# A change to a kernel

A Trainium2 kernel in raw Bass. Each change is traced through the code before it is run; then its result is given, and at the end why.

## The inputs

From the reference program:

~~~python
D_MODEL = 1024
BATCH = 1
SEQ = 512
DEPTH = 2
EPS = 1e-6
NEG_INF = -1e30
FORCE = 1e4
HEAD_DIM = 64
D_MIX = D_MODEL
GDN_HEADS = D_MIX // 4 // HEAD_DIM
GDN_WIDTH = GDN_HEADS * HEAD_DIM
GDN_CONV = 4
GDN_CHUNK = 64
NSA_HEADS = D_MIX // 2 // HEAD_DIM
NSA_WIDTH = NSA_HEADS * HEAD_DIM
NSA_KV_HEADS = 2
NSA_GROUP = NSA_HEADS // NSA_KV_HEADS
NSA_KV_WIDTH = NSA_KV_HEADS * HEAD_DIM
CMP_STRIDE = 16
CMP_LEN = 2 * CMP_STRIDE
SLC_BLOCK = 64
N_SELECT = 16
WINDOW = 512
Q_BLOCK = 128
CONV_WIDTH = D_MIX - GDN_WIDTH - NSA_WIDTH
CONV_GROUPS = 4
CONV_K = 3
ROPE_THETA = 500000.0
ROT_DIM = HEAD_DIM // 4
D_FF = ((8 * D_MODEL + 3 * 256 - 1) // (3 * 256)) * 256
IN_SIZES = (GDN_WIDTH, GDN_WIDTH, GDN_WIDTH, GDN_WIDTH, GDN_HEADS, GDN_HEADS,
            NSA_WIDTH, NSA_KV_WIDTH, NSA_KV_WIDTH, NSA_KV_WIDTH, NSA_KV_WIDTH, NSA_KV_WIDTH, NSA_KV_WIDTH,
            3 * NSA_HEADS, CONV_WIDTH, CONV_WIDTH, CONV_WIDTH)
D_IN = sum(IN_SIZES)
def setup_inputs(seed: int = 0) -> dict:
    key = jax.random.key(seed)
    ks = jax.random.split(key, 20)
    f32 = jnp.float32
    nrm = lambda k, shp, sc: jax.random.normal(k, shp, f32) * sc
    gain = lambda k, shp: 1.0 + 0.02 * jax.random.normal(k, shp, f32)
    dt = jnp.exp(jax.random.uniform(ks[5], (DEPTH, GDN_HEADS), f32) * (jnp.log(0.1) - jnp.log(0.001)) + jnp.log(0.001))
    return {
        "x": nrm(ks[0], (BATCH, SEQ, D_MODEL), 1.0),
        "positions": jnp.tile(jnp.arange(SEQ, dtype=jnp.int32)[None, :], (BATCH, 1)),
        "attn_norm": gain(ks[1], (DEPTH, D_MODEL)),
        "w_in": nrm(ks[2], (DEPTH, D_MODEL, D_IN), D_MODEL ** -0.5),
        "gdn_conv_w": nrm(ks[3], (DEPTH, GDN_CONV, 3 * GDN_WIDTH), GDN_CONV ** -0.5),
        "gdn_a_log": jnp.log(jax.random.uniform(ks[4], (DEPTH, GDN_HEADS), f32, 1.0, 16.0)),
        "gdn_dt_bias": dt + jnp.log(-jnp.expm1(-dt)),
        "gdn_norm": gain(ks[6], (DEPTH, HEAD_DIM)),
        "nsa_q_norm": gain(ks[7], (DEPTH, HEAD_DIM)),
        "nsa_k_norm": gain(ks[8], (DEPTH, 3, HEAD_DIM)),
        "nsa_cmp_pe": nrm(ks[9], (DEPTH, 2, CMP_LEN, HEAD_DIM), 0.1),
        "nsa_cmp_w1": nrm(ks[10], (DEPTH, 2, CMP_LEN * HEAD_DIM, HEAD_DIM), (CMP_LEN * HEAD_DIM) ** -0.5),
        "nsa_cmp_w2": nrm(ks[11], (DEPTH, 2, HEAD_DIM, HEAD_DIM), HEAD_DIM ** -0.5),
        "conv_w": nrm(ks[12], (DEPTH, CONV_K, CONV_WIDTH), CONV_K ** -0.5),
        "w_out": nrm(ks[13], (DEPTH, D_MIX, D_MODEL), D_MIX ** -0.5),
        "ffn_norm": gain(ks[14], (DEPTH, D_MODEL)),
        "w_gate_up": nrm(ks[15], (DEPTH, D_MODEL, 2 * D_FF), D_MODEL ** -0.5),
        "w_down": nrm(ks[16], (DEPTH, D_FF, D_MODEL), D_FF ** -0.5),
    }
def setup_inputs(seed=0):
    import zlib
    import numpy as np
    out = dict(_drawn_inputs(seed))
    spreads = {}
    factors = {'gdn_norm': 6.793, 'nsa_q_norm': 8.0, 'nsa_k_norm': 8.0, 'ffn_norm': 2.808}
    for name, (base, spread) in spreads.items():
        noise = np.random.default_rng([zlib.crc32(name.encode()), seed]).standard_normal(out[name].shape)
        drawn = base * np.exp(spread * noise) if base else spread * noise
        out[name] = __import__('jax').numpy.asarray(drawn.astype(out[name].dtype))
    for name, factor in factors.items():
        out[name] = (out[name] * factor).astype(out[name].dtype)
    return out
~~~

## The kernel

This version passes the check below. Parts that the changes do not touch are left out, as marked.

~~~python
from collections import namedtuple
from contextlib import ExitStack
import numpy as np
import concourse.bass as bass
from concourse import mybir
F32 = mybir.dt.float32
F32R = mybir.dt.float32r
BF16 = mybir.dt.bfloat16
I32 = mybir.dt.int32
ALU = mybir.AluOpType
ACT = mybir.ActivationFunctionType
AX = mybir.AxisListType.X
P = 128
EPS = 1e-6
NEG = -1e30
HEAD = 64
CMP_STRIDE, CMP_LEN = 16, 32
ROPE_THETA = 500000.0
ROT = HEAD // 4
HALF = ROT // 2
SLOT = 288
N_PARAMS = 16
N_PLAIN = 3
N_TSLOTS = 5
T_ORDER = ("T1", "T2", "T4", "T3")
T_READY = (2, 3, 3, 4)
LAG_TRANSPOSE, LAG_PV = 3, 6
N_SLOTS = 24
CMP_SLOTS = (8, 9)
RECUR_SLOTS = (3, 6, 10, 12)
EVACUATE_FIRST = (3, 5, 14)
OG_SLOT = 13
OUT_SLOTS = (22, 23)
RSQRT_SEED = 1597463007.0
Params = namedtuple("Params", "an fn cw scw alog dtb gng qg kg pe_c w2c")
class Semaphores(dict):
    def __init__(self, nc, ctx):
        self.nc, self.ctx = nc, ctx
    def __missing__(self, name):
        self[name] = self.ctx.enter_context(self.nc.semaphore(name))
        return self[name]
    def at(self, name, value, layer):
        return self[name], layer * PER_LAYER.get(name, 0) + value
PER_LAYER = {
    "A": 4, "Dm": 32, "Lmask": 1, "PcT": 2, "TD": 128, "a_hi": 22, "a_lo": 22, "cadd": 4, "cexp": 1,
    "cfac": 1, "cmax": 1, "cmem": 1, "cmp": 3, "cmp_hid": 1, "cmp_kn": 1, "cmp_th": 1, "cmp_u": 1, "cmx": 1,
    "conv": 6, "conv_w": 96, "cprob": 2, "cpt": 2, "cpv": 4, "csc": 2, "cy": 6, "d_in": 64, "d_out": 16, "dabs": 4, "dexp": 4,
    "ev_act": 16, "ev_dve": 10, "exp": 64, "g": 1, "gT": 6, "gback": 6, "gcum": 1, "geg": 1, "geg2": 1, "gexp": 1,
    "gexp1": 1, "gln": 1, "gr": 4, "gram": 4, "gsq": 1, "gsum": 1, "gtm": 6, "gtr": 6, "gy": 1, "gsc": 41, "hhi": 16,
    "hlo": 16, "hop": 20, "hop_act": 8, "hop_dve": 16, "hps": 16, "inverse": 24, "kcT": 1, "kgain": 2, "khi": 2, "klo": 2, "kn": 1, "kps": 2, "kred": 2, "ksq": 2, "mix_hi": 4,
    "mix_lo": 4, "mixc_hi": 2, "mixc_lo": 2, "mixg_hi": 2, "mixg_lo": 2, "mm": 130, "ngth": 1, "nmax": 24, "nq2": 4,
    "norm_gains": 16, "ffn_gains": 16, "oS": 4, "roots": 2, "rootps": 2, "rstd": 2, "rb2": 1, "unscaled": 2, "og": 4, "ogT": 2, "ored": 1, "oroot": 1, "osq": 1, "pTa": 24, "pTd": 24,
    "params": 160, "pscaled": 48, "ptr": 48, "pv": 8, "qdec": 1, "qhi": 4, "qkmask": 1, "qkn": 1, "qlo": 4, "qn": 4,
    "qnT": 4, "qnps": 4, "qps": 4, "qred": 4, "qrms": 1, "qseed": 1, "qsq": 4, "roped": 1, "scan": 1, "score": 24,
# ... lines 55 to 61 stand in the diff
        self.engine, self.sem, self.n = engine, sem, 0
    def __call__(self, instruction):
        self.n += 1
        instruction.then_inc(self.sem, 1)
        self.engine.wait_ge(self.sem, self.n)
def trunk(nc, A, out):
    T, D = A["x"].shape[1:]
    DEPTH = A["w_in"].shape[0]
    DFF = A["w_down"].shape[1]
    NT, KD = T // P, D // P
    GH, NH, NG = D // 4 // HEAD, D // 2 // HEAD, 2
    GW, NW, KW = GH * HEAD, NH * HEAD, NG * HEAD
    NC = T // CMP_STRIDE - 1
    NW1 = NC + 2
    FT = DFF // P // 2
    assert (T, D, GH, NH) == (512, 1024, 4, 8) and FT * 2 * P == DFF
    o = np.cumsum([0, GW, GW, GW, GW, GH, GH, NW] + [KW] * 6 + [3 * NH, GW, GW, GW]).tolist()
    GQ, GK, GV, GZ, GB, GA, NQ, KC, VC, KS, VS, KWN, VWN, NGT, CB, CC, CX = o[:17]
    ZG = GA + GH - GZ
    CHUNKS = [("gq", GQ, 256, "C"), ("gk", GK, 256, "C"), ("gv", GV, 256, "C"), ("zg", GZ, ZG + 3 * NH, "T"),
              ("kv", KS, 512, "A"), ("kv", KS, 512, "B"),
              ("cmp", KC, 256, "C"), ("cc", CC, 256, "C"),
              ("nq", NQ, 512, "A"), ("nq", NQ, 512, "B"),
              ("cx", CX, 256, "C"), ("cb", CB, 256, "C")]
    N_IN = len(CHUNKS)
    N_OUT = 2 * (D // 512)
    OUT_KS = ((2, 3, 6, 7), (0, 1, 4, 5))
    OUT_BANKS = ((2, 3, 0, 1), (4, 5, 6, 7))
    DOWN = [(0, 4), (4, 4), (8, FT - 8)]
    PER_HALF = FT + 2 * len(DOWN)
    FFN0 = N_IN + N_OUT
    N_CHUNKS = FFN0 + 2 * PER_HALF
    def is_fast(cnt):
        return N_PLAIN <= cnt < 2 * FT
    def block_of(c):
        f, i = divmod(c - FFN0, PER_HALF)
        return f * FT + i if c >= FFN0 and i < FT else None
    def chunk_of(cnt):
        return FFN0 + cnt // FT * PER_HALF + cnt % FT
    def splits(c):
        return c + 1 + sum(is_fast(cnt) for cnt in map(block_of, range(FFN0, c + 1)) if cnt is not None)
# ... lines 103 to 118 left out
    def mm_through(n):
        return sum(PAIR_MM[GROUPS[m][1]] if paired(m) else 1 for m in range(n + 1))
    def tile_done(n, t):
        return mm_through(n) - (1 if t == 0 else 0)
    def banks_before(n):
        return sum(len(PAIR_TILES[GROUPS[m][1]]) if paired(m) else 1 for m in range(n))
# ... lines 125 to 135 left out
    with ExitStack() as ctx:
# ... lines 137 to 139 left out
        S = Semaphores(nc, ctx)
# ... lines 141 to 146 left out
        prm = [Params(sb(f"an{l}", [P, KD]), sb(f"fn{l}", [P, KD]), sb(f"cw{l}", [P, 6, 4]), sb(f"scw{l}", [P, 2, 3]),
# ... lines 148 to 163 left out
        hhi = sb("hT_hi", [P, KD, T], F32R)
# ... lines 165 to 167 left out
        hlo = sb("hT_lo", [P, KD, T], F32R)
# ... lines 169 to 187 left out
        ps = ctx.enter_context(nc.psum_tensor("ps", [P, 8, 512], F32))
        def at(off, *shape):
            v = arena[:, off:off + int(np.prod(shape))]
            if len(shape) == 2:
                return v.rearrange("p (a b) -> p a b", a=shape[0])
            if len(shape) == 3:
                return v.rearrange("p (a b c) -> p a b c", a=shape[0], b=shape[1])
            if len(shape) == 4:
                return v.rearrange("p (a b c d) -> p a b c d", a=shape[0], b=shape[1], c=shape[2])
            return v
        junk = pbuf[:, 1024:2048]
        rb = rbt[:]
        sums = at(20480, KD, T)
# ... lines 201 to 289 left out
        def input_hi(act, ks, l):
            for k in ks:
                act.wait_ge(*S.at("hps", k + 1, l))
                nc.scalar.activation(hhi[:, k, :], ps[:, 4 + k % 4, :], ACT.Copy, scale=prm[l].an[:, k:k + 1]
                                     ).then_inc(S["hhi"], 1)
        def input_lo(dve, ks, l):
            for k in ks:
                dve.wait_ge(*S.at("hhi", k + 1, l))
                nc.vector.scalar_tensor_tensor(out=hlo[:, k, :], in0=ps[:, 4 + k % 4, :], scalar=prm[l].an[:, k:k + 1],
                                               in1=hhi[:, k, :].bitcast(F32), op0=ALU.mult, op1=ALU.subtract
                                               ).then_inc(S["hlo"], 1)
        def input_block(t, k):
            return nc.tensor.transpose(ps[:, 4 + k % 4, t * P:(t + 1) * P], x[:, t, k * P:(k + 1) * P], ident[:])
        def load_gains(sp, l):
            p = prm[l]
            sp.dma_start(p.an[:], A["attn_norm"][l].rearrange("(k p) -> p k", p=P)).then_inc(S["norm_gains"], 16)
        def load_params(sp, l):
            p = prm[l]
            sp.dma_start(p.fn[:], A["ffn_norm"][l].rearrange("(k p) -> p k", p=P)).then_inc(S["ffn_gains"], 16)
# ... lines 309 to 407 left out
        def quarter(v, k0, h):
            return v[:, k0:k0 + 4, h * T // 2:(h + 1) * T // 2]
        def a_operand(name, b):
            if name in A_QUARTERS:
                return quarter((hhi, hlo)[b], *A_QUARTERS[name])
            return quarter((shi, slo)[b], *S_QUARTERS[name])
# ... lines 414 to 419 left out
        def loads(c):
            return sum(3 if N_IN <= i < FFN0 else 2 if i >= FFN0 and (i - FFN0) % PER_HALF < FT else 2 if i < N_IN and CHUNKS[i][0] == "zg" else 1
# ... lines 422 to 481 left out
        def sync_layer(sp, l):
            for c in range(2, N_CHUNKS):
# ... lines 484 to 487 left out
                if cnt is not None and is_fast(cnt):
                    sp.wait_ge(*S.at("sum", 1 + 4 * (cnt - N_PLAIN) + 4, l))
# ... lines 490 to 549 left out
        def tensor_layer(pe, l):
            def first_transposes():
                pe.wait_ge(S["consts"], 1)
                keep_warm(14)
                for t in range(NT):
                    pe.wait_ge(S[f"x_in{t}"], 16)
                    for k in range(4):
                        mm = input_block(t, k)
                        if t == NT - 1:
                            mm.then_inc(S["hps"], 1)
                    keep_warm(4 if t < NT - 1 else 12)
                first_transpose(4)
                first_transpose(5)
            def keep_warm(n):
                for _ in range(n):
                    nc.tensor.transpose(ps[:, 3, 0:P], ident[:], ident[:])
            def first_transpose(k):
                pe.wait_ge(*S.at("hlo", k - 3, l))
                for t in range(NT):
                    mm = input_block(t, k)
                mm.then_inc(S["hps"], 1)
            def tile_transposes(t, m):
                pe.wait_ge(*S.at("x_down", 12 + t + 1, m - 1))
                if t == 0:
                    pe.wait_ge(*S.at("hlo", 4, m))
                for k in range(4, KD):
                    mm = input_block(t, k)
                    if t == NT - 1:
                        mm.then_inc(S["hps"], 1)
            def root_rows():
                pe.wait_ge(*S.at("rstd", 1, l))
                for t in range(NT):
                    mm = nc.tensor.transpose(ps[:, 6, t * P:(t + 1) * P], st[:, 8, 8 + t:9 + t].broadcast_to([P, P]), ident[:])
                mm.then_inc(S["rootps"], 1)
            def raw_block(t, k):
                return nc.tensor.transpose(ps[:, k % 4, t * P:(t + 1) * P], x[:, t, k * P:(k + 1) * P], ident[:])
            def raw_first_half():
                pe.wait_ge(*S.at("x_res", NT, l))
                for k in range(KD // 2):
                    for t in range(NT):
                        mm = raw_block(t, k)
                    mm.then_inc(S["hps"], 1)
            def raw_tile(t):
# ... lines 593 to 598 stand in the diff
                        mm.then_inc(S["hps"], 1)
            def first_groups():
                w = CHUNKS[0][2]
                W, h = (slot(whi, 0, KD, w), slot(wlo, 0, KD, w)), (hhi, hlo)
                if l == 0:
                    pe.wait_ge(S["act_first"], NT + 1)
                    for k0 in (0, 2):
                        for ready, part in ((S["hhi"], 0), (S["hlo"], 1)):
                            for k in (k0, k0 + 1):
                                pe.wait_ge(ready, k + 1)
                                for g in range(2):
                                    nc.tensor.matmul(ps[:, in_bank(g), :], W[0][:, k, g * P:(g + 1) * P], h[part][:, k, :],
                                                     start=part == 0 and k == 0, stop=False)
                            if k0:
                                first_transpose(6 + part)
                pe.wait_ge(*S.at("w_hi", 1, l))
                for half in range(0 if l else 1, 2):
                    for g in range(2):
                        if half == 0 and l:
                            pe.wait_ge(*S.at("x_down", 12 + g + 1, l - 1))
                        for ready, part in ((S.at("hhi", 0, l), 0), (S.at("hlo", 0, l), 1)):
                            for k in range(4 * half, 4 * half + 4):
                                pe.wait_ge(ready[0], ready[1] + k + 1)
                                nc.tensor.matmul(ps[:, in_bank(g), :], W[0][:, k, g * P:(g + 1) * P], h[part][:, k, :],
                                                 start=part == 0 and k == 0, stop=False)
                        if half == 0 and g == 0 and l:
                            tile_transposes(NT - 1, l)
                pe.wait_ge(*S.at("w_lo", 1, l))
                for g in range(2):
                    three_pass(ps[:, in_bank(g), :], lambda b, k: W[b][:, k, g * P:(g + 1) * P], lambda b, k: h[b][:, k, :],
                               2, range(KD), False, True, S["mm"])
                    if g == 0:
                        root_rows()
            def three_pass(out_ap, a, b, part, kts, first, last, sem=None):
                ab, bb = ((0, 0), (0, 1), (1, 0))[part]
                for i, k in enumerate(kts):
                    mm = nc.tensor.matmul(out_ap, a(ab, k), b(bb, k), start=first and i == 0,
                                          stop=last and i == len(kts) - 1)
                if sem is not None:
                    mm.then_inc(sem, 1)
            def in_group(n, part):
# ... lines 640 to 653 left out
                h = (hhi, hlo)
# ... lines 655 to 667 left out
            def pair_part(n, t, half, part):
# ... lines 669 to 677 left out
                W, h = (slot(whi, c, KD // 2, 512), slot(wlo, c, KD // 2, 512)), (hhi, hlo)
# ... lines 679 to 697 left out
            def cmp_second():
                pe.wait_ge(*S.at("cmp_hid", 1, l))
                for k in range(2):
                    for g in range(NG):
                        rows = slice(k * HEAD, (k + 1) * HEAD)
                        mm = nc.tensor.matmul(ps[0:NC, (3, 7)[k], g * HEAD:(g + 1) * HEAD],
                                              hid[rows, 0, g * NC:(g + 1) * NC], prm[l].w2c[rows, :],
# ... lines 705 to 876 left out
            def scores(k):
# ... lines 878 to 892 left out
                for i in tiles_of(s):
                    n, c0 = max(256, (i + 1) * P), 256 if i == 1 else 0
                    for part in range(3):
                        for a in range(2):
                            rows = slice(a * HEAD, (a + 1) * HEAD)
                            nc.tensor.matmul(ps[:, b0 + a, c0:c0 + n],
                                             hhi[rows, (p, 4 + p, p)[part], i * P:(i + 1) * P],
                                             hlo[rows, (br, br, 2 + br)[part], 0:n],
# ... lines 901 to 1052 left out
            def ffn_first():
                pe.wait_ge(*S.at("w_lo", splits(FFN0), l))
                W = (slot(whi, FFN0, KD, 256), slot(wlo, FFN0, KD, 256))
                h = (hhi, hlo)
                pe.wait_ge(*S.at("hlo", KD + KD // 2, l))
# ... lines 1058 to 1063 left out
                pe.wait_ge(*S.at("hlo", KD + KD, l))
# ... lines 1065 to 1079 left out
                return mm
            def fast_block(cnt):
                c, j = chunk_of(cnt), cnt - N_PLAIN
                X, Y, Z = (fast_bank(cnt, name) for name in "XYZ")
                if cnt == N_PLAIN:
                    pe.wait_ge(*S.at("gsc", N_PLAIN - 1, l))
                elif cnt == FT:
                    pe.wait_ge(*S.at("x_down", 7, l))
                else:
                    pe.wait_ge(*S.at("gsc", halves_done(cnt - 1, 0), l))
                pe.wait_ge(*S.at("w_lo", splits(c) - 1, l))
                block_product(c, "A11", "B11", X, True, False).then_inc(S["prod"], 1)
                if cnt == N_PLAIN:
                    pe.wait_ge(*S.at("sum_lo", 4, l))
                if cnt == FT:
                    pe.wait_ge(*S.at("x_down", 8, l))
                else:
                    pe.wait_ge(*S.at("up_mul", halves_done(cnt - 1, 0), l))
                pe.wait_ge(*S.at("sum_lo", 4 + 4 * j + 1, l))
                block_product(c, "S1", "T1", Z, True, False).then_inc(S["prod"], 1)
                pe.wait_ge(*S.at("p_copy", 3 * j + 1, l))
                pe.wait_ge(*S.at("sum_lo", 4 + 4 * j + 2, l))
                block_product(c, "S2", "T2", Y, False, False).then_inc(S["prod"], 1)
                pe.wait_ge(*S.at("w_lo", splits(c), l))
                block_product(c, "A12", "B21", X, False, True).then_inc(S["prod"], 1)
                pe.wait_ge(*S.at("p_copy", 3 * j + 3, l))
                pe.wait_ge(*S.at("sum_lo", 4 + 4 * j + 4, l))
                block_product(c, "S3", "T3", Y, False, False).then_inc(S["prod"], 1)
                pe.wait_ge(*S.at("p_add", 2 * j + 1, l))
                block_product(c, "S4", "B22", Z, False, True).then_inc(S["mm"], 1)
                pe.wait_ge(*S.at("p_add", 2 * j + 2, l))
                block_product(c, "A22", "T4", Y, False, True).then_inc(S["mm"], 1)
            for f in range(2):
                for i in range(FT):
                    c, cnt = FFN0 + f * PER_HALF + i, f * FT + i
                    if cnt == 0:
                        ffn_first()
                        continue
                    if is_fast(cnt):
# ... lines 1119 to 1124 stand in the diff
                        if i >= 3:
                            pe.wait_ge(*S.at("up_mul" if s else "gsc", cnt - 1, l))
                        elif f == 1:
                            pe.wait_ge(*S.at("x_down", 4 + 2 * i + s + 1, l))
                        for part in range(3):
                            three_pass(ps[:, ffn_bank(cnt, s), :], lambda b, k: W[b][:, k, s * P:(s + 1) * P],
                                       lambda b, k: h[b][:, k, :], part, range(KD), part == 0, part == 2,
                                       S["mm"] if part == 2 else None)
                for ch in range(2):
                    for q, (k0, kn) in enumerate(DOWN):
                        c = FFN0 + f * PER_HALF + FT + ch * 3 + q
                        pe.wait_ge(*S.at("w_lo", splits(c), l))
                        if ch == 0:
                            pe.wait_ge(*S.at("a_lo", f * FT + k0 + kn, l))
                        W = (slot(whi, c, kn, 512), slot(wlo, c, kn, 512))
                        a = (ahi, alo)
                        for t in range(NT):
                            if q == 0 and f == 0 and ch == 0 and t == 0:
                                pe.wait_ge(*S.at("roots", 2, l))
                            if q == 0 and f == 1 and ch == 0:
                                pe.wait_ge(*S.at("x_down", t + 1, l))
                            for part in range(3):
                                three_pass(ps[:, (4 if ch == 0 else 0) + t, :],
                                           lambda b, k: a[b][:, k0 + k, t * P:(t + 1) * P], lambda b, k: W[b][:, k, :],
                                           part, range(kn), q == 0 and part == 0, q == 2 and part == 2,
                                           S["mm"] if part == 2 else None)
                            if l + 1 < DEPTH and f == 1 and ch == 1:
                                if q == 0 and t == 0:
                                    pe.wait_ge(*S.at("x_down", 12, l))
                                    for k in range(4):
                                        for u in range(NT):
                                            mm = input_block(u, k)
                                        mm.then_inc(S["hps"], 1)
                                if q == 2 and t:
                                    tile_transposes(t - 1, l + 1)
        def scalar_layer(act, l):
            def split_hi(c, l=l):
                if c >= N_CHUNKS:
                    c, l = c - N_CHUNKS, l + 1
# ... lines 1164 to 1173 left out
                nc.scalar.activation(whi[:, c % 2, 0:kt * w], raw[:, c % 2, 0:kt * w], ACT.Copy).then_inc(S["w_hi"], 1)
            def block_hi(c, part):
                act.wait_ge(*S.at(f"w_in{c % 2}", 16 * loads(c), l))
                act.wait_ge(*S.at("mm", mm_count(c - 2), l))
                dst, src = slot(whi, c, KD, 256), slot(raw, c, KD, 256)
                if part == 0:
                    nc.scalar.activation(dst[:, 0:4, 0:P], src[:, 0:4, 0:P], ACT.Copy).then_inc(S["w_hi"], 1)
                else:
                    nc.scalar.activation(dst[:, 4:8, :], src[:, 4:8, :], ACT.Copy).then_inc(S["w_hi"], 1)
            def t_hi(c, n):
                name = T_ORDER[n]
                act.wait_ge(*S.at("sum", 1 + 4 * (block_of(c) - N_PLAIN) + T_READY[n], l))
                nc.scalar.activation(w_operand(c, name, 0), t_bank(name), ACT.Copy).then_inc(S["sum_hi"], 1)
            def sum_hi(q):
                act.wait_ge(*S.at("sum", 1, l))
                k0, h = S_PARTS[q]
                nc.scalar.activation(quarter(shi, k0, h), quarter(sums, k0, h), ACT.Copy).then_inc(S["sum_hi"], 1)
            def copy_p1(cnt):
                act.wait_ge(*S.at("prod", 5 * (cnt - N_PLAIN) + 1, l))
                if cnt == N_PLAIN:
                    act.wait_ge(*S.at("up_mul", N_PLAIN - 1, l))
                elif cnt == FT:
                    act.wait_ge(*S.at("x_down", 8, l))
                nc.scalar.activation(fast_bank(cnt, "Y"), fast_bank(cnt, "X"), ACT.Copy).then_inc(S["p_copy"], 1)
            def copy_u2(cnt):
                act.wait_ge(*S.at("prod", 5 * (cnt - N_PLAIN) + 3, l))
                nc.scalar.activation(u2c, fast_bank(cnt, "Y"), ACT.Copy).then_inc(S["p_copy"], 1)
            def copy_p5(cnt):
                act.wait_ge(*S.at("prod", 5 * (cnt - N_PLAIN) + 2, l))
                nc.scalar.activation(p5c, fast_bank(cnt, "Z"), ACT.Copy).then_inc(S["p_copy"], 1)
            def gate_silu(cnt, h):
                act.wait_ge(*S.at("gsc", halves_done(cnt, h), l))
                v = token_half(ft[:, cnt % 2, :], h) if is_fast(cnt) else ft[:, cnt % 2, :]
                nc.scalar.activation(v, v, ACT.Silu).then_inc(S["silu"], 1)
            def block_a_hi(cnt):
                act.wait_ge(*S.at("up_mul", halves_done(cnt, 1), l))
                nc.scalar.activation(ahi[:, cnt % FT, :], ft[:, cnt % 2, :], ACT.Copy).then_inc(S["a_hi"], 1)
            def raw_hi(c):
                act.wait_ge(*S.at("ffn_gains", 16, l))
                for k in (2 * c, 2 * c + 1):
# ... lines 1214 to 1219 stand in the diff
                name = CHUNKS[GROUPS[n][0]][0]
                root = st[:, 8, 8 + t:9 + t]
                act.wait_ge(*S.at("mm", tile_done(n, t), l))
                b = ps[:, in_bank(n, t), :]
                if name == "kv":
                    i = ev(kv[:, t, :], b, root)
                else:
                    if t == 0:
                        act.wait_ge(*S.at("cmp", 1, l))
                    i = ev(nq[:, t, :].rearrange("p (m a d) -> p a m d", a=2, d=HEAD),
                           b.rearrange("p (a m d) -> p a m d", a=2, d=HEAD), root)
                i.then_inc(S["ev_act"], 1)
            def empty_group(n):
                c, g, _ = GROUPS[n]
                if paired(n):
                    for t in PAIR_TILES[g]:
                        empty_pair(n, t)
                    return
                name = CHUNKS[c][0]
                root = st[:, 8, 8 + g:9 + g]
                act.wait_ge(*S.at("mm", mm_through(n), l))
                b = ps[:, in_bank(n), :]
                if name == "cmp":
                    if g == 0:
                        act.wait_ge(*S.at("vbs", 1, l))
                        act.wait_ge(*S.at("gback", 4, l))
                        act.wait_ge(*S.at("params", 16 * (N_PARAMS - 6), l))
                    act.wait_ge(*S.at("unscaled", g + 1, l))
                    ev(x2[:, g, :, T:XW:2], prm[l].pe_c[:, g, :].rearrange("p (o m) -> p o m", o=1).broadcast_to([P, 2, 16]))
                    for gg in range(2):
                        rows = slice(gg * HEAD, (gg + 1) * HEAD)
                        ev(x2[0:HEAD, g, gg, 0:T], b[rows, :])
                        i = ev(x2[HEAD:P, g, gg, 0:T - 1], b[rows, 1:T])
                elif name == "zg":
                    ev(z[:, g, :], b[:, 0:GW], root)
                    ev(ngt[:, g, :], b[:, ZG:ZG + 3 * NH], root)
                    i = ev(gbuf[:, g, :], b[:, GW:GW + 2 * GH], root)
                else:
                    act.wait_ge(*S.at("gtr", 6, l))
                    i = ev(ccb[:, g, :], b[:, :])
                i.then_inc(S["ev_act"], 1)
            def hop_act(s):
# ... lines 1262 to 1268 left out
                else:
                    nc.scalar.activation(cMT[t % 2], b.rearrange("p (h c) -> p h c", h=GH), ACT.Copy, scale=-1.0
# ... lines 1271 to 1286 left out
            if l == 0:
# ... lines 1288 to 1290 left out
                nc.scalar.activation(whi[:, 0, 0:half], raw[:, 0, 0:half], ACT.Copy).then_inc(S["act_first"], 1)
                input_hi(act, range(2, 4), l)
                act.wait_ge(S["prefetched0"], 16)
                nc.scalar.activation(whi[:, 0, half:2 * half], raw[:, 0, half:2 * half], ACT.Copy).then_inc(S["w_hi"], 1)
# ... lines 1295 to 1303 left out
            for n in range(len(GROUPS)):
# ... lines 1305 to 1319 left out
                if n == 23:
                    act.wait_ge(*S.at("cmp_u", 1, l))
                    nc.scalar.activation(hid[:, 2, :], hid[:, 1, :], ACT.Tanh, scale=0.7978845608028654
# ... lines 1323 to 1338 left out
                if n == 9:
                    act.wait_ge(*S.at("gy", 1, l))
                    nc.scalar.activation(gsc[:, 1, :].rearrange("p (t h) -> p t h", t=NT), gbuf[:, :, 0:GH],
                                         ACT.Tanh, scale=0.5)
                    nc.scalar.activation(prm[l].alog[:], prm[l].alog[:], ACT.Exp)
                    nc.scalar.activation(gsc[:, 8, :], gsc[:, 8, :], ACT.Exp, scale=-1.0).then_inc(S["gexp"], 1)
# ... lines 1345 to 1355 left out
                if n == 12:
                    act.wait_ge(*S.at("gtr", 6, l))
                    nc.scalar.activation(zt, z, ACT.Tanh, scale=0.5).then_inc(S["zth"], 1)
# ... lines 1359 to 1362 left out
                if 13 <= n <= 16:
# ... lines 1364 to 1367 left out
                    for h in range(GH):
                        i = nc.scalar.activation(dB[:, h, :], ps[:, 7, h * P:(h + 1) * P], ACT.Abs, scale=-1.0,
# ... lines 1370 to 1374 left out
                    nc.scalar.activation(dA, dB, ACT.Exp, scale=-1.0).then_inc(S["dexp"], 1)
                if paired(n) and g == 5:
                    split_hi(used + 2)
                if n == 23:
                    act.wait_ge(*S.at("vprod", 1, l))
                    nc.scalar.activation(ngt[:], ngt[:], ACT.Tanh, scale=0.5).then_inc(S["ngth"], 1)
# ... lines 1381 to 1409 left out
            for br in range(2):
                act.wait_ge(*S.at("kps", br + 1, l))
                ev(hlo[:, br, :], ps[:, K_BANKS[br], :]).then_inc(S["khi"], 1)
# ... lines 1413 to 1415 left out
            def query_hi(m):
                act.wait_ge(*S.at("qps", m + 1, l))
                ev(hhi[:, m, :], ps[:, Q_BANKS[m], :]).then_inc(S["qhi"], 1)
# ... lines 1419 to 1439 left out
            unroped_T(1)
            unroped_T(2)
            query_hi(1)
            unroped_T(3)
            query_hi(2)
            for k in range(N_SLOTS + LAG_TRANSPOSE):
                if k == 1:
                    query_hi(3)
                if k % 6 == 5 and k >= 11:
                    mix_hi((k - 11) // 6)
                if k in EVACUATE_FIRST:
                    evacuate(k - LAG_TRANSPOSE)
                if k < N_SLOTS:
                    exp(k, 0)
                if 0 <= k - LAG_TRANSPOSE < N_SLOTS and k not in EVACUATE_FIRST:
                    evacuate(k - LAG_TRANSPOSE)
                if k < N_SLOTS:
                    exp(k, 1)
                if k == N_SLOTS + 1:
                    act.wait_ge(*S.at("pv", 7, l))
                    split_hi(13)
                if k == 4:
                    act.wait_ge(*S.at("cmax", 1, l))
                    nc.scalar.activation(Pc, Pc, ACT.Exp).then_inc(S["cexp"], 1)
                if k in CMP_SLOTS:
                    par = CMP_SLOTS.index(k)
                    act.wait_ge(*S.at("cpt", par + 1, l))
                    ev(PcT[:, par, :], ps[:, 7, :]).then_inc(S["PcT"], 1)
                if k == OG_SLOT + 1:
                    act.wait_ge(*S.at("state", NT, l))
                    nc.scalar.activation(zt, og, ACT.Square).then_inc(S["osq"], 1)
                if k in (OG_SLOT + 2, OG_SLOT + 3):
                    m = k - OG_SLOT - 2
                    ev(ahi[:, 6 + m, :], ccb[:, m, :]).then_inc(S["mixc_hi"], 1)
                if k in OUT_SLOTS:
                    m = OUT_SLOTS.index(k)
                    act.wait_ge(*S.at("ogT", m + 1, l))
                    ev(ahi[:, m, :], ps[:, 7, :]).then_inc(S["mixg_hi"], 1)
            mix_hi(NH // 2 - 1)
            split_hi(N_IN + 2)
# ... lines 1480 to 1485 stand in the diff
            for t in range(NT):
                if t == NT - 1:
                    split_hi(FFN0 + 1)
                    raw_hi(2)
# ... lines 1490 to 1495 stand in the diff
                for i in range(FT + 1):
                    c, cnt = FFN0 + f * PER_HALF + i, f * FT + i
                    nxt = block_of(c + 1)
                    prepare = nxt is not None and is_fast(nxt)
                    if c > FFN0:
                        if prepare:
                            block_hi(c + 1, 0)
                        elif i:
                            split_hi(c + 1)
                    if cnt == 1:
                        for q in range(4):
                            sum_hi(q)
                    if i:
                        gate_silu(cnt - 1, 1)
                    fast = i < FT and is_fast(cnt)
                    if fast:
                        copy_p1(cnt)
                    if prepare:
                        t_hi(c + 1, 0)
                    if i:
                        block_a_hi(cnt - 1)
                    if prepare:
                        t_hi(c + 1, 1)
                    if fast:
                        copy_p5(cnt)
                        copy_u2(cnt)
                    if prepare:
                        t_hi(c + 1, 2)
                        t_hi(c + 1, 3)
                        block_hi(c + 1, 1)
                    if fast:
                        gate_silu(cnt, 0)
                for i in range(FT, PER_HALF):
                    c = FFN0 + f * PER_HALF + i
                    if f == 0 and i == PER_HALF - 2:
                        block_hi(c + 2, 0)
                        for n in range(4):
                            t_hi(c + 2, n)
                        block_hi(c + 2, 1)
                    elif c + 2 <= N_CHUNKS and not (f == 0 and i == PER_HALF - 1):
# ... lines 1536 to 1546 left out
        def pool_layer(pool, chain, l):
# ... lines 1548 to 1628 left out
            nc.gpsimd.tensor_tensor(z.rearrange("p t (h d) -> p (t h) d", d=HEAD), z.rearrange("p t (h d) -> p (t h) d", d=HEAD),
                                    prm[l].gng[:].rearrange("p (o d) -> p o d", o=1).broadcast_to([P, NT * GH, HEAD]), ALU.mult
# ... lines 1631 to 1697 left out
        def vector_layer(dve, chain, l):
# ... lines 1699 to 1701 left out
            def raw_lo(c):
                for k in (2 * c, 2 * c + 1):
                    dve.wait_ge(*S.at("hhi", KD + k + 1, l))
                    V.scalar_tensor_tensor(out=hlo[:, k, :], in0=ps[:, k % 4, :], scalar=prm[l].fn[:, k:k + 1],
                                           in1=hhi[:, k, :].bitcast(F32), op0=ALU.mult, op1=ALU.subtract
                                           ).then_inc(S["hlo"], 1)
# ... lines 1708 to 1714 left out
            def conv(j):
# ... lines 1716 to 1722 left out
                chain(V.tensor_scalar(y, v[:, 0:T], prm[l].cw[:, j, 3:4], None, ALU.mult))
                for d in range(1, 4):
                    ins = V.scalar_tensor_tensor(out=y[:, d:T], in0=v[:, 0:T - d], scalar=prm[l].cw[:, j, 3 - d:4 - d],
# ... lines 1726 to 1743 left out
            def cmp_norm(piece):
# ... lines 1745 to 1756 left out
                if piece == 2:
                    newton()
                    newton()
                    for g in range(NG):
                        cols = slice(g * HEAD, (g + 1) * HEAD)
                        ins = V.scalar_tensor_tensor(out=kcn[0:NC, 0, cols], in0=kcn[0:NC, 0, cols], scalar=y[:, g:g + 1],
                                                     in1=prm[l].kg[0:NC, 0, :], op0=ALU.mult, op1=ALU.mult)
# ... lines 1764 to 1783 left out
            def gates():
# ... lines 1785 to 1789 left out
                chain(V.tensor_tensor(th4(y), gbuf[:, :, GH:2 * GH], row4(prm[l].dtb), ALU.add))
# ... lines 1791 to 1796 left out
                V.scalar_tensor_tensor(out=th4(gsc[:, 0, :]), in0=th4(a), scalar=-1.0, in1=row4(prm[l].alog), op0=ALU.mult,
# ... lines 1798 to 1841 left out
            def diag_merge():
# ... lines 1843 to 1852 left out
                prod = dtmp.rearrange("p (r c m) -> p r c m", r=16, c=8)
                v3, t3 = vT.rearrange("p (c k) -> p c k", c=8), ps[:, HALF_BANK, P:2 * P].rearrange("p (r c) -> p r c", r=16)
                chain(V.tensor_tensor(prod, row(Dm[:, 16:32, 0:16]), big(th), ALU.mult))
                V.tensor_reduce(v3.rearrange("p c k -> p k c"), prod, AX, ALU.add).then_inc(S["vprod"], 1)
                dve.wait_ge(*S.at("vprod", 1, l))
                dve.wait_ge(*S.at("img_act", 2, l))
                chain(V.tensor_tensor(prod, row(Ti[:, 1]), big(v3), ALU.mult))
                chain(V.tensor_reduce(t3, prod, AX, ALU.add, negate=True))
# ... lines 1861 to 1869 left out
            def short_conv(m):
                v, y = cpre[:, m, 0:T], ccb[:, m, :]
                chain(V.tensor_scalar(y, v, prm[l].scw[:, m, 2:3], None, ALU.mult))
                for d in range(1, 3):
                    chain(V.scalar_tensor_tensor(out=y[:, d:T], in0=v[:, 0:T - d], scalar=prm[l].scw[:, m, 2 - d:3 - d],
# ... lines 1875 to 1882 left out
            def k_norm(br):
                k, r3 = k4(br), st[:, 5, br * 8:(br + 1) * 8].rearrange("p (t g o) -> p t g o", t=NT, o=1)
                chain(V.tensor_tensor(k, k, r3.broadcast_to([P, NT, NG, HEAD]), ALU.mult))
                V.tensor_tensor(k, k, prm[l].kg[:, 1 + br:2 + br, :].rearrange("p (o a) d -> p o a d", o=1)
# ... lines 1887 to 1905 left out
            def q_norm(t):
# ... lines 1907 to 1911 left out
                V.tensor_tensor(q3, q3, prm[l].qg[:].rearrange("p (o d) -> p o d", o=1).broadcast_to([P, NH, HEAD]), ALU.mult
# ... lines 1913 to 2008 left out
            def key_lo(br):
                dve.wait_ge(*S.at("khi", br + 1, l))
                lo_part(hlo[:, 2 + br, :], ps[:, K_BANKS[br], :], hlo[:, br, :], S["klo"])
            def query_lo(m):
                dve.wait_ge(*S.at("qhi", m + 1, l))
                lo_part(hhi[:, 4 + m, :], ps[:, Q_BANKS[m], :], hhi[:, m, :], S["qlo"])
# ... lines 2015 to 2089 left out
            def lo_part(dst, full, hi, done):
                V.tensor_tensor(dst, full, hi.bitcast(F32), ALU.subtract).then_inc(done, 1)
# ... lines 2092 to 2098 left out
                if k < N_SLOTS:
                    maximum(k)
                if 0 < k <= N_SLOTS:
                    invert_sum(k - 1)
                if 0 <= k - LAG_TRANSPOSE < N_SLOTS and k not in EVACUATE_FIRST:
                    evacuate(k - LAG_TRANSPOSE)
                if k % 6 == 5 and k >= 11:
                    mix_lo((k - 11) // 6)
                if k == 1:
                    query_lo(2)
                    query_lo(3)
                if k == 2:
                    cmp_softmax(0)
                if k == LAG_TRANSPOSE:
                    recurrence(0, 0)
                    cmp_softmax(1)
                if k == 5:
                    cmp_softmax(2)
                if k in RECUR_SLOTS and k != LAG_TRANSPOSE:
                    recurrence(RECUR_SLOTS.index(k), 0)
                if k - 1 in RECUR_SLOTS:
                    recurrence(RECUR_SLOTS.index(k - 1), 1)
                if OG_SLOT + 2 <= k < OG_SLOT + 6:
                    gdn_finish(k - OG_SLOT - 2)
                if k in (OG_SLOT + 6, OG_SLOT + 7):
                    m = k - OG_SLOT - 6
                    dve.wait_ge(*S.at("mixc_hi", m + 1, l))
                    lo_part(alo[:, MIX_LO[6 + m], :], ccb[:, m, :], ahi[:, 6 + m, :], S["mixc_lo"])
                if k in OUT_SLOTS:
                    m = OUT_SLOTS.index(k)
                    dve.wait_ge(*S.at("mixg_hi", m + 1, l))
                    lo_part(alo[:, MIX_LO[m], :], ps[:, 7, :], ahi[:, m, :], S["mixg_lo"])
            mix_lo(NH // 2 - 1)
            for pair in range(2):
                for t in range(NT):
                    dve.wait_ge(*S.at("mm", mm_count(N_IN + 2 * pair) + t + 1, l))
                    xs = x[:, t, pair * 512:(pair + 1) * 512]
                    V.tensor_tensor(xs, ps[:, OUT_BANKS[pair][t], :], xs, ALU.add).then_inc(S["x_res"], 1)
                raw_lo(2 * pair)
# ... lines 2138 to 2148 stand in the diff
                    chain(V.tensor_tensor(dst, in0, in1, op))
                dve.nop().then_inc(S["sum"], 1)
            def token_sums_lo(q):
                dve.wait_ge(*S.at("sum_hi", q + 1, l))
                k0, h = S_PARTS[q]
                lo_part(quarter(slo, k0, h), quarter(sums, k0, h), quarter(shi, k0, h), S["sum_lo"])
            def t_sum(c, n):
                b = half_blocks(slot(raw, c, KD, 256))
                j, name = block_of(c) - N_PLAIN, T_ORDER[n]
                if n == 0:
                    dve.wait_ge(*S.at(f"w_in{c % 2}", 16 * loads(c), l))
                    dve.wait_ge(*S.at("sum_lo", 4 + 4 * j, l))
                if name in ("T2", "T4"):
                    dve.wait_ge(*S.at("sum", 1 + 4 * j + n, l))
                in0, in1 = {"T1": (b["12"], b["11"]), "T3": (b["22"], b["12"]),
                            "T2": (b["22"], t_bank("T1")), "T4": (b["21"], t_bank("T2"))}[name]
                V.tensor_tensor(t_bank(name), in0, in1, ALU.subtract).then_inc(S["sum"], 1)
            def t_lo(c, n):
                j, name = block_of(c) - N_PLAIN, T_ORDER[n]
                if n == 0:
                    dve.wait_ge(*S.at("mm", mm_count(c - 2), l))
                dve.wait_ge(*S.at("sum_hi", 4 + 4 * j + n + 1, l))
                lo_part(w_operand(c, name, 1), t_bank(name), w_operand(c, name, 0), S["sum_lo"])
            def z_add(cnt):
                dve.wait_ge(*S.at("p_copy", 3 * (cnt - N_PLAIN) + 3, l))
                Z = fast_bank(cnt, "Z")
                V.tensor_tensor(Z, Z, u2c, ALU.add).then_inc(S["p_add"], 1)
            def c22_add(cnt):
                dve.wait_ge(*S.at("prod", 5 * (cnt - N_PLAIN) + 5, l))
                V.tensor_tensor(p5c, fast_bank(cnt, "Y"), p5c, ALU.add).then_inc(S["p_add"], 1)
            def gate_scale(cnt, h):
                if is_fast(cnt):
                    dve.wait_ge(*(S.at("mm", mm_count(chunk_of(cnt)), l) if h else S.at("prod", 5 * (cnt - N_PLAIN) + 4, l)))
                    dst, src, r = token_half(ft[:, cnt % 2, :], h), fast_bank(cnt, "XY"[h]), token_half(rb, h)
                else:
                    dve.wait_ge(*S.at("mm", mm_count(chunk_of(cnt)) - 1, l))
                    dst, src, r = ft[:, cnt % 2, :], ps[:, ffn_bank(cnt, 0), :], rb
                if cnt >= 2:
                    dve.wait_ge(*S.at("a_lo", cnt - 1, l))
                V.tensor_tensor(dst, src, r, ALU.mult).then_inc(S["gsc"], 1)
            def gate_up(cnt, h):
                dve.wait_ge(*S.at("silu", halves_done(cnt, h), l))
                g = ft[:, cnt % 2, :]
                if is_fast(cnt):
                    dve.wait_ge(*(S.at("p_add", 2 * (cnt - N_PLAIN) + 2, l) if h else S.at("mm", mm_count(chunk_of(cnt)) - 1, l)))
# ... lines 2194 to 2293 left out
~~~

## The check

Each version is built for the chip and then run in the instruction-level simulator with its race detector on. The run must end, and the outputs must be finite and agree with the reference within bounds. A version can fail by a data race, a semaphore race, a deadlock, NaN or inf, wrong values, a read of memory that it has not written, or a refusal by the build. The simulator fills memory that was never written with NaN and refuses most reads of bytes that still belong to an earlier tile.

## Change 1, to the kernel above

~~~diff
--- before.py
+++ after.py
@@ -55,7 +55,7 @@
     "silu": 41, "ssq1": 8, "ssq_next": 8, "state": 4, "szero": 1, "tdzero": 1, "img_act": 2, "img_dve": 4, "imgzero": 1, "solved": 1, "vprod": 1, "up_mul": 41,
     "vbs": 1, "vcr": 1, "vnew": 4, "w1": 32, "wS": 4, "w_hi": 69, "w_in0": 624, "w_in1": 640, "w_lo": 69, "x_down": 16,
     "x_res": 8, "zgate": 1, "zth": 1,
-    "prod": 95, "p_copy": 57, "p_add": 38, "sum": 77, "sum_hi": 80, "sum_lo": 80,
+    "prod": 95, "p_copy": 57, "full": 8, "p_add": 38, "sum": 77, "sum_hi": 80, "sum_lo": 80,
 }
 class Chain:
     def __init__(self, engine, sem):
@@ -593,6 +593,7 @@
                 pe.wait_ge(*S.at("x_res", NT + t + 1, l))
                 if t == 0:
                     pe.wait_ge(*S.at("hlo", KD + KD // 2, l))
+                    pe.wait_ge(*S.at("full", KD // 2, l))
                 for k in range(KD // 2, KD):
                     mm = raw_block(t, k)
                     if t == NT - 1:
@@ -1119,6 +1120,8 @@
                         fast_block(cnt)
                         continue
                     pe.wait_ge(*S.at("w_lo", splits(c), l))
+                    if cnt == 1:
+                        pe.wait_ge(*S.at("full", KD, l))
                     W = (slot(whi, c, KD, 256), slot(wlo, c, KD, 256))
                     h = (hhi, hlo)
                     for s in range(2):
@@ -1214,6 +1217,10 @@
                     act.wait_ge(*S.at("hps", KD + k + 1, l))
                     nc.scalar.activation(hhi[:, k, :], ps[:, k % 4, :], ACT.Copy, scale=prm[l].fn[:, k:k + 1]
                                          ).then_inc(S["hhi"], 1)
+            def raw_full(c):
+                for k in range(4 * c, 4 * c + 4):
+                    nc.scalar.activation(sums[:, k, :], ps[:, k % 4, :], ACT.Copy, scale=prm[l].fn[:, k:k + 1]
+                                         ).then_inc(S["full"], 1)
             def ev(dst, src, scale=1.0):
                 return nc.scalar.activation(dst, src, ACT.Copy, scale=scale)
             def empty_pair(n, t):
@@ -1480,6 +1487,7 @@
             split_hi(N_IN + 3)
             raw_hi(0)
             raw_hi(1)
+            raw_full(0)
             for t in range(NT):
                 norm_square_part(act, t, l)
             split_hi(FFN0)
@@ -1490,6 +1498,7 @@
                     raw_hi(3)
                 act.wait_ge(*S.at("x_res", NT + t + 1, l))
                 norm_square_part(act, NT + t, l)
+            raw_full(1)
             act.wait_ge(*S.at("rootps", 2, l))
             ev(rb, ps[:, 6, :]).then_inc(S["roots"], 1)
             for f in range(2):
@@ -2138,11 +2147,8 @@
                 raw_lo(2 * pair + 1)
             token_roots()
             def token_sums():
-                dve.wait_ge(*S.at("hlo", KD + KD, l))
+                dve.wait_ge(*S.at("full", KD, l))
                 a11, a12, a21, a22 = ((k0, h) for h in range(2) for k0 in (0, 4))
-                for q in (a11, a21, a22):
-                    V.tensor_tensor(quarter(sums, *q), quarter(hhi, *q).bitcast(F32), quarter(hlo, *q).bitcast(F32), ALU.add)
-                chain(V.tensor_tensor(quarter(sums, *a12), quarter(hhi, *a12).bitcast(F32), quarter(hlo, *a12).bitcast(F32), ALU.add))
                 q11, q12, q21, q22 = (quarter(sums, *q) for q in (a11, a12, a21, a22))
                 for dst, in0, in1, op in ((q22, q21, q22, ALU.add), (q21, q11, q21, ALU.subtract),
                                           (q11, q22, q11, ALU.subtract), (q12, q12, q11, ALU.subtract)):
~~~

### Trace

1. The hunks in order.
 - `PER_LAYER` gains `"full": 8`.
 - `raw_tile` (PE) gains a wait for `full` at `KD // 2` = 4 when t == 0.
 - The FFN loop (PE) gains a wait for `full` at `KD` = 8 at cnt == 1.
 - A new ACT helper `raw_full(c)` reads `ps[:, k % 4, :]` for k = 4c..4c+3, scales by `fn[:, k]`, writes `sums[:, k, :]` and increments `full`.
 - `raw_full(0)` is placed after `raw_hi(1)`.
 - `raw_full(1)` is placed after the t loop, ahead of the `rootps` wait.
 - `token_sums` (DVE) waits for `full` 8 instead of `hlo` 16, and loses four adds (three plain, one chained) that built `sums` from `hhi` and `hlo`.

2. Semaphore `full`. Only ACT increments it: 4 from `raw_full(0)` and 4 from `raw_full(1)`, so 8 per layer, which matches `PER_LAYER`. Waits are 4, 8 and 8 in layer 0, and 12, 16 and 16 in layer 1. One FIFO engine increments it, so each threshold names fixed instructions. No ambiguity arises here.

3. Operands. `fn[:, k:k+1]` is a [128,1] scale and was already loaded for `raw_hi`, which waits on `ffn_gains`. The input is PSUM fp32, 512 wide, in one bank. The output is a 512-float SBUF row of `sums = at(20480, KD, T)`. ACT may read PSUM and write SBUF. Legal.

4. Values. Formerly `sums` = hi + lo with lo = ps*fn - hi. Now it is ps*fn directly in fp32. The difference is at rounding level. `token_sums` then updates q22, q21, q11 and q12 in place as before. All 8 rows are written before `full` reaches 8, so nothing unwritten is read.

5. Does the PE overwrite a bank before `raw_full` has read it? `raw_full(0)` reads banks 0..3 holding k = 0..3. The PE reuses them in `raw_tile(0)` for k = 4..7, which now waits for `full` 4. For `raw_full(1)`, the printed guard is the cnt == 1 wait for `full` 8. `ffn_first` comes ahead of it, and its bank choice is left out. It starts after `hlo` 12, while banks 0..3 are still receiving or holding k = 4..7, which points to other banks for its first products. Its remaining lines are not shown.

6. Deadlock? `raw_full(0)` needs only `hps` 8+4, already met through `raw_hi(1)`. It precedes ACT's waits for `x_res` NT+1 and later, and the PE waits for `full` 4 in `raw_tile(0)`. `raw_full(1)` follows `raw_hi(3)`, which waits for `hps` 16 from the last `raw_tile`. The PE reaches cnt == 1 after `ffn_first`, and ACT needs nothing from cnt == 1 to run `raw_full(1)`. No cycle.

7. Arena bytes of `sums`. They are now written before the second output pair has finished. `raw_hi(0)` follows `hps` 9, which follows the PE's `x_res` NT wait, so the mixing phase has fed pair 0 by then. Still live are the `ahi`/`alo` rows that pair 1 multiplies. Here `ahi`, `alo` and `sums` are live together and must be disjoint. The declarations are left out, so this stays unproved, though plausible.

8. The removed `hlo` 16 wait. `token_sums` no longer reads `hlo` or `hhi`, so the data need goes away. The PE waits for `hlo` 16 itself in `ffn_first`. The DVE queue still issues `raw_lo(3)` before `token_sums`.

9. What else reads banks 0..3 while `raw_full` does? `raw_lo` on DVE: `in0=ps[:, k % 4, :]` after `hhi` KD+k+1. Trip k = 0: ACT writes `hhi[0]` and increments to 9, and DVE may read bank 0. ACT continues with k = 1, 2, 3. Before the change ACT never returned to the bank, so hi-before-lo ordered both readers of each bank. Now ACT goes straight from `raw_hi(1)` into `raw_full(0)` and reads bank 0 again with no wait at all.

10. Is there any line making ACT wait for DVE's `raw_lo`? `raw_full` contains no `wait_ge`. The nearest ACT wait before it is `hps` 12, which the PE increments in `raw_first_half` after `x_res` NT. DVE increments `x_res` NT before it starts `raw_lo(0)`. So `raw_lo` k = 0..3 and `raw_full` k = 0..3 are unordered on banks 0, 1, 2 and 3, all quadrants. The same holds at the end: `raw_full(1)` against `raw_lo(2)` and `raw_lo(3)`, with only `hps` 16 behind ACT.

11. Both sides only read, so no data is overwritten. Does that matter? The Trainium skill's PSUM page states that two different engines on one bank × quadrant at once raise `PSUM_COLLISION`, ScalarE read with VectorE read included, and that colliding reads return wrong data. Nominal timing may keep them apart (DVE on bank 3 while ACT is on bank 0), but no semaphore ensures it.

12. Does the rest of the kernel observe this rule? `t_hi` waits by `T_READY = (2, 3, 3, 4)`. T1 is produced by the first `sum` increment, yet ACT reads it only after the second, which is when DVE's T2 subtraction that reads `t_bank("T1")` is over. T2 is likewise held to 3, past the T4 subtraction that reads it. Such waits have no data purpose beyond keeping the two engines off one bank, if those buffers are PSUM banks as the name says. The new reads have no counterpart to that care.

13. Weighing. Counts, legality, values and progress hold. The arena overlap and `ffn_first` banks rest on unseen lines and look sound. The standing fault is the unordered ACT and DVE access to banks 0..3, met first in layer 0 at `raw_full(0)` against `raw_lo(0)` and `raw_lo(1)`. The forecast is a PSUM bank conflict reported as a race. The doubt is whether the detector counts two reads that nominal timing may separate.

Verdict before the run: it fails with a data race (chance of passing: 33 in 100).

### Result

The version failed with a data race.

~~~text
PsumBankConflict: PSUM bank conflict (core 0): Activation READ(ps) and the earlier DVE READ(ps) both use PSUM bank 0, partitions 0-31, and nothing orders them: the earlier instruction is DVE instruction #411 and engine Activation is only synchronized with DVE instructions through #410.
Prior Instruction I-13691 : DVE TensorScalarPtr wait:S[hhi]>=9 out=[dt.float32r@hT_lo_set:[[4096, 128], [1, 512]]] in=[dt.float32@ps_set:[[4096, 128], [1, 512]], dt.float32@fn0_set:[[8, 128], [1, 1]], dt.float32@hT_hi_set:[[4096, 128], [1, 512]]] op0=AluOpType.mult reverse0=False op1=AluOpType.subtract reverse1=False apply_transpose=False is_tensor_scalar_addr=False is_scalar_tensor_tensor=True is_tensor_tensor_scan=False negate_second_output=False  update:S[hlo]++1
Current Instruction I-10357 : ACT Activation out=[dt.float32@arena_set+20480:[[24584, 128], [1, 512]]] in=[dt.float32@ps_set:[[4096, 128], [1, 512]], 0, dt.float32@fn0_set:[[8, 128], [1, 1]], 0] func=ActivationFunctionType.Copy  update:S[full]++1
  Fi
~~~

## Trying a fix

Steps 9 to 11 found it. Activation is `raw_full(0)` at k = 0, bank 0, writing `arena_set+20480`; DVE #411 is `raw_lo(0)`, which waited for `hhi` 9 and increments `hlo`. Activation knows DVE only through #410. Each `raw_full` read needs that bank's `hlo` count, KD + k + 1.

~~~diff
--- before.py
+++ after.py
@@ -1220,4 +1220,5 @@
             def raw_full(c):
                 for k in range(4 * c, 4 * c + 4):
+                    act.wait_ge(*S.at("hlo", KD + k + 1, l))
                     nc.scalar.activation(sums[:, k, :], ps[:, k % 4, :], ACT.Copy, scale=prm[l].fn[:, k:k + 1]
                                          ).then_inc(S["full"], 1)
~~~

Each second read of a bank now follows the DVE read of it, in both calls of `raw_full`. The `hlo` counts come from one engine, and `raw_lo` needs only `hhi` counts that ACT has already issued, so no cycle arises. The remaining risk is what the first fault may hide: an earlier user of the arena bytes of `sums`, or a product of `ffn_first` in banks 0 to 3. Both rest on unprinted lines, so a pass is likely but not certain. Chance of passing: 75 in 100.

The patched version passed the check.

The run confirms that the per-bank `hlo` wait clears the report and that nothing hidden behind it fails in the simulator; the patched version was not run on a chip. It cures the fault with the `hlo` count that each shared bank needs. It rules out the overlap of ACT's second read with the `raw_lo` read of the same bank; with ACT on a lower bank and DVE on a higher one the two may still overlap. Both calls of `raw_full` get the wait, so the second half is mended too, though no run tested that half alone.

## Why change 1 failed

Two engines on one PSUM bank and quadrant must be ordered, even when both only read. The rule is in the message and in the Trainium skill's PSUM page, which reports `PSUM_COLLISION` and wrong data for ScalarE against VectorE reads, so a chip would be harmed whenever the two overlap. Whether they overlap here was not run. Before the change, `hhi` ordered the two readers, and ACT came back to a bank only through `hps`, raised behind `hlo` 12.

The trace in hindsight. The forecast was right, and steps 9 and 10 decided it.

Step 9 is false in "Before the change ACT never returned to the bank": `raw_hi(2)` reads banks 0 and 1 again for k = 4 and 5, protected by `hps` 13 and 14, which PE raises after `hlo` 12.

Step 10 is false in "with only `hps` 16 behind ACT": the loop's last `x_res` wait, NT+4 = 8, also precedes `raw_full(1)`. It still does not order `raw_lo(2)` and `raw_lo(3)`, so that second race stands by the code; the patched version closes it with `hlo` 13 to 16.

The result settles step 13's doubt about two reads. Steps 5 and 7 rested on left-out lines; the passing run supports them in the simulator.

To carry over. When an engine gains a second read of a PSUM bank that another engine also reads, check that the two reads are ordered wherever they share a quadrant, directly or through a third engine; the old order of first reader before second does not cover the return, and read against read counts.
